# A change to a kernel

A Trainium2 kernel in raw Bass. Each change is traced through the code before it is run; then its result is given, and at the end why.

## The inputs

From the reference program:

~~~python
D_MODEL = 1024
BATCH = 1
SEQ = 1024
DEPTH = 1
DEC_BATCH = 1
DEC_SEQ = 32
PAST_LEN = 128
CHUNK = 64
HEAD_DIM = 64
CONV_DIM = 256
CONV_K = 3
FOX_HEADS = 8
FOX_DIM = FOX_HEADS * HEAD_DIM
MEM_HEADS = 4
MEM_DIM = MEM_HEADS * HEAD_DIM
N_MEM = 256
MIX_DIM = CONV_DIM + FOX_DIM + MEM_DIM
IN_COLS = 3 * CONV_DIM + 3 * FOX_DIM + FOX_HEADS + MEM_DIM
D_FF = 2816
Q_BLOCK = 128
EPS = 1e-6
F32 = jnp.float32
kernel_name = 'hybrid_streaming_conv_fox_memory_step'
_drawn_inputs = setup_inputs
def setup_inputs(seed: int = 0) -> dict:
    key = jax.random.key(seed)
    ks = jax.random.split(key, 32)
    def nrm(k, shape, scale=1.0):
        return jax.random.normal(k, shape, F32) * scale
    def gain(k, n):
        return 1.0 + 0.02 * jax.random.normal(k, (DEPTH, n), F32)
    return {
        'x_prompt': nrm(ks[0], (BATCH, SEQ, D_MODEL)),
        'x_sample': nrm(ks[1], (DEC_BATCH, DEC_SEQ, D_MODEL)),
        'cache_fox_k': nrm(ks[2], (DEPTH, DEC_BATCH, PAST_LEN, FOX_HEADS, HEAD_DIM)),
        'cache_fox_v': nrm(ks[3], (DEPTH, DEC_BATCH, PAST_LEN, FOX_HEADS, HEAD_DIM)),
        'cache_fox_logf': jax.nn.log_sigmoid(2.0 + nrm(ks[4], (DEPTH, DEC_BATCH, PAST_LEN, FOX_HEADS), 0.5)),
        'state_conv': nrm(ks[5], (DEPTH, DEC_BATCH, CONV_K - 1, CONV_DIM)),
        'cache_mem_k': nrm(ks[6], (DEPTH, DEC_BATCH, N_MEM, MEM_HEADS, HEAD_DIM)),
        'cache_mem_v': nrm(ks[7], (DEPTH, DEC_BATCH, N_MEM, MEM_HEADS, HEAD_DIM)),
        'mem_prompt': nrm(ks[8], (BATCH, N_MEM, D_MODEL)),
        'norm_ffn1': gain(ks[9], D_MODEL),
        'w_ffn1_gate': nrm(ks[10], (DEPTH, D_MODEL, D_FF), D_MODEL ** -0.5),
        'w_ffn1_up': nrm(ks[11], (DEPTH, D_MODEL, D_FF), D_MODEL ** -0.5),
        'w_ffn1_down': nrm(ks[12], (DEPTH, D_FF, D_MODEL), D_FF ** -0.5),
        'norm_mix': gain(ks[13], D_MODEL),
        'w_in': nrm(ks[14], (DEPTH, D_MODEL, IN_COLS), D_MODEL ** -0.5),
        'b_forget': 2.0 + nrm(ks[15], (DEPTH, FOX_HEADS), 0.5),
        'conv_w': nrm(ks[16], (DEPTH, CONV_K, CONV_DIM), CONV_K ** -0.5),
        'conv_b': nrm(ks[17], (DEPTH, CONV_DIM), 0.02),
        'q_norm_fox': gain(ks[18], HEAD_DIM),
        'k_norm_fox': gain(ks[19], HEAD_DIM),
        'q_norm_mem': gain(ks[20], HEAD_DIM),
        'k_norm_mem': gain(ks[21], HEAD_DIM),
        'norm_mem': gain(ks[22], D_MODEL),
        'w_mem_kv': nrm(ks[23], (DEPTH, D_MODEL, 2 * MEM_DIM), D_MODEL ** -0.5),
        'w_out': nrm(ks[24], (DEPTH, MIX_DIM, D_MODEL), MIX_DIM ** -0.5),
        'norm_ffn2': gain(ks[25], D_MODEL),
        'w_ffn2_gate': nrm(ks[26], (DEPTH, D_MODEL, D_FF), D_MODEL ** -0.5),
        'w_ffn2_up': nrm(ks[27], (DEPTH, D_MODEL, D_FF), D_MODEL ** -0.5),
        'w_ffn2_down': nrm(ks[28], (DEPTH, D_FF, D_MODEL), D_FF ** -0.5),
        'norm_final': gain(ks[29], D_MODEL),
    }
def setup_inputs(seed=0):
    import zlib
    import numpy as np
    out = dict(_drawn_inputs(seed))
    spreads = {}
    factors = {'cache_fox_logf': 33.176,
     'norm_ffn1': 4.687,
     'conv_b': 34.477,
     'q_norm_fox': 48.733,
     'k_norm_fox': 7.917,
     'q_norm_mem': 8.0,
     'k_norm_mem': 11.071,
     'norm_mem': 2.786,
     'norm_ffn2': 7.963,
     'norm_final': 8.569,
     'state_conv': 3.53}
    for name, (base, spread) in spreads.items():
        noise = np.random.default_rng([zlib.crc32(name.encode()), seed]).standard_normal(out[name].shape)
        drawn = base * np.exp(spread * noise) if base else spread * noise
        out[name] = __import__('jax').numpy.asarray(drawn.astype(out[name].dtype))
    for name, factor in factors.items():
        out[name] = (out[name] * factor).astype(out[name].dtype)
    return out
~~~

## The kernel

This version passes the check below. Parts that the changes do not touch are left out, as marked.

~~~python
import concourse.bass as bass
import concourse.mybir as mybir
from concourse.alu_op_type import AluOpType as ALU
from contextlib import ExitStack, nullcontext
F32 = mybir.dt.float32
F32R = mybir.dt.float32r
BF16 = mybir.dt.bfloat16
ACT = mybir.ActivationFunctionType
AX = mybir.AxisListType
P = 128
EPS = 1e-6
MASKED = -1e30
EXP_LN_SET = "natural_log_exp_and_others"
SILU_SET = "silu_and_others"
def hybrid_step(nc, i, o):
    D = i["x_prompt"].shape[2]
# ... lines 17 to 26 left out
    T = SEQ + DEC
# ... lines 28 to 33 left out
    PT = SEQ // P
    NF = DFF // (2 * P)
    HALF, QC = T // 2, T // 4
# ... lines 37 to 44 left out
    with ctx:
        def sb(name, shape, dt=F32, scope=ctx):
            return scope.enter_context(nc.sbuf_tensor(name, shape, dt))
        def sem(name):
            return ctx.enter_context(nc.semaphore(name))
        PS = ctx.enter_context(nc.psum_tensor("banks", [P, 8 * 512], F32))
        def bank(b, n, rows=P):
            return PS[0:rows, 512 * b:512 * b + n]
# ... lines 53 to 75 left out
        g1 = ExitStack()
        HH1 = sb("hforms1_hi", [P, 7, 4, QC], F32R, g1)
        HL1 = sb("hforms1_lo", [P, 7, 4, QC], F32R, g1)
        HH0 = sb("hforms0_hi", [P, 7, 4, QC], F32R, g1)
        HL0 = sb("hforms0_lo", [P, 7, 4, QC], F32R, g1)
        HH, HL = (HH0, HH1), (HL0, HL1)
        FT = sb("hforms_f32", [P, 2, 8, QC], F32, g1)
        nr = sb("ffn_rstd", [P, T], F32, g1)
        xst = sb("x_again", [P, 2, HALF], F32, g1)
        SS = sb("w_sums", [P, 4, 4 * P], F32, g1)
        wxh = sb("w_more_hi", [P, 2, 4 * P], F32R, g1)
        wxl = sb("w_more_lo", [P, 2, 4 * P], F32R, g1)
        ge = ExitStack()
        sb("beside_first_sums", [P, 64], F32, ge)
        SSE = sb("first_w_sums", [P, 4, 4 * P], F32, ge)
        nre = sb("first_rstd", [P, HALF], F32, ge)
        ge.close()
# ... lines 93 to 99 stand in the diff
        KS1 = sb("k_hi_twice", [P, PAIR, KEYS], F32R, ax)
        KS2 = sb("k_lo_and_one", [P, PAIR, KEYS], F32R, ax)
        VO = sb("v_and_ones", [P, NT + 1, PAIR, P], F32, ax)
        ktok = sb("k_by_token", [P, NT, P], F32, ax)
        ax.close()
        xT = sb("xT", [P, KT, T])
        g2 = ExitStack()
        xtokb = sb("x_by_token_b", [P, NT - 5, D], F32, g2)
        g2.close()
        g2 = ExitStack()
        sq2 = sb("ffn_squares", [P, 2, KT, QC], F32, g2)
        sb("rest_of_forms1", [P, 14 * 4 * QC - KT * T - 2 * KT * QC], F32, g2)
        g3 = ExitStack()
        xtoka = sb("x_by_token_a", [P, 5, D], F32, g3)
# ... lines 114 to 162 left out
        PRT = sb("probsT", [P, 4, 512], F32, xs)
# ... lines 164 to 192 left out
        FFN = semaphores("ffn", "gate_loaded up_loaded gate_sums up_sums gate_hi up_hi gate_lo up_lo gate_sums_lo "
                         "up_sums_lo gate_done up_done gate_m1 up_m1 gate_c up_c silu prod stored forms forms_hi forms_lo "
                         "spilled0 spilled1 again back act_loaded0 act_loaded1 act_loaded2 act_loaded3 act_hi act_lo "
                         "wd_loaded0 wd_loaded1 wd_loaded2 wd_loaded3 wd_hi wd_lo down_done down_out resid")
# ... lines 197 to 213 left out
        NG = len(ATTEND)
# ... lines 215 to 222 left out
        def split3(eng, out, w_hi, w_lo, x_hi, x_lo, first, last, added=False):
# ... lines 224 to 231 left out
        SUMS_IN = {"fox": {n: n - 1 for n in range(1, 7)}, "mem": {n: n - 1 for n in range(1, 5)}}
# ... lines 233 to 283 left out
        BLOCKS = {k: key_blocks(k) for k in ("fox", "mem")}
# ... lines 285 to 288 left out
        SBANK = [2, 3, 6]
# ... lines 290 to 296 left out
        NPROJ = {k: len(PROJ[k]) for k in PROJ}
        NSQ = {k: len(NORMED[k]) for k in PROJ}
        NRM = {k: nrm_count(k, NSQ[k] - 1) for k in PROJ}
        NV = {"fox": 3, "mem": 1}
        NTT = {k: len(TT[k]) for k in TT}
        NB = {k: len(BLOCKS[k]) for k in BLOCKS}
# ... lines 303 to 315 left out
        def sums_before(n, c):
            return 3 * sum(x < c for x in DVE_SUMS[n])
        TOK_BANK = [3, 4, 5, 7]
        OBANK = [0, 1, 2, 3, 4, 5, 6, 7]
        def out_bank(c, d):
# ... lines 321 to 327 stand in the diff
        RUNS = [(n, p, zs) for n in range(2)
                for p, zs in [(p, (0,)) for p in range(LEAD)] + [(p, (0, 1)) for p in range(LEAD, NF)] +
                             [(p, (1,)) for p in range(LEAD)]]
        NU, NS = NF + LEAD, 2 * NF
        FORMS_AT = [4 * kk + 2 for kk in range(4)]
        FORMS_LO_AT = [4 * kk + 4 for kk in range(4)]
        STEP0 = [sum(len(r[2]) for r in RUNS[:u]) for u in range(2 * NU)]
        LAST = [STEP0[u] + len(RUNS[u][2]) - 1 for u in range(2 * NU)]
        def products(n):
            r = []
            for u in range(NU * n, NU * n + NU):
                zs = RUNS[u][2]
                for which in ("gate", "up"):
                    for x, z in enumerate(zs):
                        b0 = 3 * x if len(zs) == 2 or which == "gate" else 3
                        r.append((which, u, STEP0[u] + x, z, b0, x == 0, x == len(zs) - 1))
# ... lines 344 to 383 left out
        def _(sp):
            def load_x(c):
                for t in XG[c]:
                    s, n = TILES[t]
                    src = xp[s:s + n, :] if t < PT else xsm[:, :]
                    sp.dma_start(x_tokens(t, n), src).then_inc(x0[f"loaded{c}"], 16)
# ... lines 390 to 403 left out
            def store_act(s):
# ... lines 405 to 407 left out
                sp.wait_ge(FFN["prod"], 4 * s + 4)
                sp.dma_start(act_rows[2 * p:2 * p + 2, :, HALF * z:HALF * z + HALF].rearrange("j p n -> p j n"),
                             actf[:, :, :].rearrange("p (j c) n -> p j (c n)", j=2)).then_inc(FFN["stored"], 16)
# ... lines 411 to 413 left out
            def second_half(n, kk):
                sp.wait_ge(FFN["spilled1"], 16 * n + 16)
                if kk:
                    sp.wait_ge(FFN["forms"], 6 * (8 * n + 4 + kk - 1) + 2)
# ... lines 418 to 499 left out
            def load_mixer(v):
                kind, it = MIXER[v]
                src = {"conv": [(w_in, U0), (w_in, C0), (w_in, B0)], "fox": [(w_in, Q0), (w_in, K0), (w_in, V0)],
# ... lines 503 to 553 left out
            def store_tokens(g):
# ... lines 555 to 557 left out
                last = 3 if kind == "fox" else 1
                sp.wait_ge(A["tcopied"], upto(NTT, g) + last)
                dst = o[f"{kind}_k_prompt"][0, 0].rearrange("(t p) h d -> p t (h d)", p=P)
                sp.dma_start(dst[:, :, c:c + P], ktok[:, 0:nt, :]).then_inc(A["stored"], 16)
                if kind == "fox":
                    dst = o["fox_k_sample"][0, 0].rearrange("p h d -> p (h d)")
                    sp.dma_start(dst[:, c:c + P], ktok[0:DEC, PT, :]).then_inc(A["stored"], 16)
                sp.wait_ge(A["tcopied"], upto(NTT, g + 1))
                dst = o[f"{kind}_v_prompt"][0, 0].rearrange("(t p) h d -> p t (h d)", p=P)
# ... lines 567 to 634 left out
            for t in range(NT):
                s, n = TILES[t]
                sp.wait_ge(fin["dve"], f_done(t))
                dst = o["y_prompt"][0][s:s + n, :] if t < PT else o["y_sample"][0]
# ... lines 639 to 644 left out
        def _(pool):
# ... lines 646 to 711 left out
            pool.wait_ge(CONVS["stored"], 32 * ITER["conv"])
# ... lines 713 to 728 left out
        def _(act):
            def x_copy(t):
                s, n = TILES[t]
                for h in range(2 if t in XG[2] else 1):
                    act.wait_ge(x0["turned"], 2 * t + h + 1)
                    act.activation(xT[:, 4 * h:4 * h + 4, s:s + n],
                                   bank(XBANK[t] + h, 512).rearrange("p (k n) -> p k n", k=4)[:, :, 0:n],
                                   ACT.Copy).then_inc(x0["copied_hi" if h else "copied_lo"], 1)
            def norm_squares(n, c, ready, ks=(0, KT)):
                s, w = CHUNKS[c]
                ready(c)
                if c - 1 in DVE_SUMS[n]:
                    act.wait_ge(NORM[n]["sums"], sums_before(n, c))
# ... lines 742 to 751 left out
            def first_rough(n):
                N, w = NORM[n], CHUNKS[0][1]
                act.wait_ge(N["mean"], 1)
                act.activation(nsum[:, 0:w], bank(DBANK[0], w), ACT.Copy).then_inc(N["taken"], 1)
# ... lines 756 to 762 left out
            def norm_hi(n, c, ks):
                N = NORM[n]
                s, w = CHUNKS[c]
                for k in ks:
                    act.wait_ge(N["dve"], 11 * c + 3 + k + 1)
                    act.activation(hh[:, k, s:s + w], hf[:, k % 4, 0:w], ACT.Copy).then_inc(N["hi"], 1)
# ... lines 769 to 778 left out
            def part_hi(which, u, part):
                f = FFN
                G, before = (GSLOT, 0) if which == "gate" else (USLOT, 4)
                r = raw[:, :, :].rearrange("p a (h n) -> p (a h) n", n=4 * P)
                q, n = ((0, 1), (1, 2), (3, 1), (4, 2), (6, 1))[part]
                if part in (1, 3):
                    act.wait_ge(f[f"{which}_sums"], 4 * u + (3 if part == 1 else 4))
                    src = sums_of(which, u)[:, 0:2, :] if part == 1 else sums_of(which, u)[:, 2:4, :]
                else:
                    act.wait_ge(f[f"{which}_loaded"], 32 * u + 32)
                    at = before + {0: 0, 2: 1, 4: 3}[part]
                    src = r[:, at:at + 1, :]
                if part < 2 and u % NU:
                    act.wait_ge(f[f"{which}_done"], 7 * LAST[u - 1] + q + n)
                elif part >= 2 and which == "gate" and u % NU:
                    act.wait_ge(f["up_done"], 7 * LAST[u - 1] + q + n)
# ... lines 795 to 817 stand in the diff
                m = 8 * n + 4 * z + kk
                act.wait_ge(f["forms"], 6 * m + 6)
                if z:
                    act.wait_ge(f["spilled0"], 16 * n + 16)
                    act.wait_ge(f["spilled1"], 16 * n + 16)
                elif n and kk == 0:
                    act.wait_ge(OUT["done"], 3 * KT)
                act.activation(HH[z][:, :, kk, :], FT[:, m % 2, 0:7, :], ACT.Copy).then_inc(f["forms_hi"], 1)
            def half_squares(n, c, ready):
                ready(c)
                s = QC * c
                act.activation(squares_of(n, c), xT[:, :, s:s + QC], ACT.Square).then_inc(FNORM["squares"], 1)
            def half_rough(n, c):
                N = FNORM
                act.wait_ge(N["mean"], 4 * n + c + 1)
                rough(N["rough"], 8 * n + 2 * c, bank(4 + c, QC), squares_of(n, c)[:, 5, :])
            def act_hi(n, z, p):
# ... lines 835 to 839 left out
                elif p == 0:
                    act.wait_ge(f["up_done"], 7 * (NS * n + NS - LEAD))
                elif p == 7:
                    act.wait_ge(f["stored"], 16 * (NS * n + NS))
                act.activation(acts(p)[:, 0, :, :], astg[:, m % 4, :, :], ACT.Copy).then_inc(f["act_hi"], 1)
            def wd_hi(n, g, p):
# ... lines 846 to 848 left out
                if NF * g + p < 4:
                    act.wait_ge(f["gate_done"], 7 * (NS * n + NS))
                    if p:
                        act.wait_ge(f["up_done"], 7 * (NS * n + NS) - (0, 3, 1, 0)[p])
                else:
                    act.wait_ge(f["down_done"], e - 3)
                act.activation(whi[:, e % 4, :], raw[:, e % 4, :], ACT.Copy).then_inc(f["wd_hi"], 1)
            def ffn(n, ready, weights_free, more_free):
# ... lines 857 to 865 left out
                if n == 0:
# ... lines 867 to 869 left out
                    part_hi("gate", u0, 3)
# ... lines 871 to 873 left out
                forms_hi(n, 0, 0)
                if n:
                    part_hi("gate", u0, 2)
                half_squares(n, 2, ready)
                forms_hi(n, 0, 1)
                if n:
                    part_hi("gate", u0, 3)
                half_squares(n, 3, ready)
                forms_hi(n, 0, 2)
                forms_hi(n, 0, 3)
                more_free()
                part_hi("gate", u0, 4)
                half_rough(n, 2)
                half_rough(n, 3)
                nc.scalar.preload_act_table_set(SILU_SET)
# ... lines 889 to 911 stand in the diff
                if n == 0:
                    nc.scalar.preload_act_table_set(EXP_LN_SET)
                for k in range(1, 4 * NF):
                    g, p = divmod(k, NF)
                    if n == 0 and (g, p) == (2, 6):
# ... lines 917 to 933 left out
            def conv_hi(it, b):
# ... lines 935 to 939 left out
                act.activation(whi[:, w_slot(it, b), :], raw[:, b, :], ACT.Copy).then_inc(W["hi"], 1)
# ... lines 941 to 943 left out
            def conv_step(it):
                L = CONVS
                for p, (s, w, sh, c) in enumerate(CPIECES):
                    col = s - CHUNKS[c][0] + 512 * cbank(it, 3 * c)
                    act.wait_ge(L["proj"], 9 * it + 3 * c + 1)
                    act.activation(cu[:, s:s + w], PS[:, col:col + w], ACT.Copy).then_inc(L["act"], 1)
# ... lines 950 to 962 left out
            def w_out_hi(b):
                act.wait_ge(OUT[f"loaded{b % 4}"], 16 * (b // 4) + 16)
                if b < 4:
                    act.wait_ge(A["proj"], upto(NPROJ, NG))
                    act.activation(whi[:, b, :], raw[:, b, :], ACT.Copy).then_inc(OUT["hi"], 1)
                else:
                    act.wait_ge(A["pv"], upto(NB, NG))
                    act.activation(woh[:, b - 4, :], raw[:, b - 4, :], ACT.Copy).then_inc(OUT["hi"], 1)
            def mix_hi(b):
                if b < KT - 1:
                    act.wait_ge(MIX[f"loaded{b % 3}"], 16 * (b // 3) + 16)
                    src = mst[:, b % 3, :]
                else:
                    act.wait_ge(A["mixed"], 18 * NG)
                    src = mixf[:, :]
                act.activation(hh[:, b, :], src, ACT.Copy).then_inc(MIX["hi"], 1)
            def attend(g):
                kind, it = ATTEND[g]
                proj0, sq0, nrm0, tt0, b0 = (upto(n, g) for n in (NPROJ, NSQ, NRM, NTT, NB))
                def head_rough(m):
                    w = span(kind, NORMED[kind][m])[1]
                    n = sq0 + m
                    act.wait_ge(A["sums"], n + 1)
                    rough(A["rough"], 2 * n, bank(6 + m % 2, w), hr0[:, m % 2, 0:w])
                def past_keys():
# ... lines 988 to 990 left out
                    act.activation(kT[:, at:at + n], bank(0, n), ACT.Copy).then_inc(A["past"], 1)
# ... lines 992 to 1006 left out
                def tokens(q):
# ... lines 1008 to 1010 left out
                    src = PS[0:n, 512 * b + at:512 * b + at + nt * P].rearrange("p (t n) -> p t n", t=nt)
# ... lines 1012 to 1029 left out
                def exps(n):
# ... lines 1031 to 1034 left out
                    dst = PRT[0:kr, (b0 + n) % 4, 0:w]
                    src = bank(SBANK[n % 3], w, kr)
# ... lines 1037 to 1098 left out
                last = g == NG - 1
# ... lines 1100 to 1148 left out
        def _(dve):
# ... lines 1150 to 1155 left out
            def rstd(sem_, at, ms, r0, r):
                dve.scalar_tensor_tensor(r, ms, EPS, r0, ALU.add, ALU.mult).then_inc(sem_, 1)
                dve.wait_ge(sem_, at + 1)
                dve.scalar_tensor_tensor(r, r, -0.5, r0, ALU.mult, ALU.mult).then_inc(sem_, 1)
                dve.wait_ge(sem_, at + 2)
                dve.scalar_tensor_tensor(r, r, 1.5, r0, ALU.add, ALU.mult).then_inc(sem_, 1)
                dve.wait_ge(sem_, at + 3)
            def chunk_sums(n, c):
                N, w = NORM[n], CHUNKS[c][1]
                dve.wait_ge(N["squares"], c + 1)
                for st, half in enumerate((4, 2)):
                    if st:
                        dve.wait_ge(N["sums"], 3 * c + st)
                    dve.tensor_tensor(nsq[:, 0:half, 0:w], nsq[:, 0:half, 0:w], nsq[:, half:2 * half, 0:w],
                                      ALU.add).then_inc(N["sums"], 1)
                dve.wait_ge(N["sums"], 3 * c + 2)
# ... lines 1172 to 1174 left out
                dve.tensor_tensor(nsum[:, 0:w], nsq[:, 0, 0:w], nsq[:, 1, 0:w], ALU.add).then_inc(N["sums"], 1)
# ... lines 1176 to 1182 left out
            def norm_chunk(n, c):
# ... lines 1184 to 1191 left out
                for k in range(KT):
                    if KT * c + k >= 4:
                        dve.wait_ge(N["lo"], KT * c + k - 3)
                    dve.scalar_tensor_tensor(hf[:, k % 4, 0:w], xT[:, k, s:s + w], gain[:, n, k:k + 1],
                                             nrm[:, 0:w], ALU.mult, ALU.mult).then_inc(N["dve"], 1)
# ... lines 1197 to 1200 left out
            def sums(which, u, part):
                f, SS = FFN, sums_of(which, u)
                r = raw[:, :, :].rearrange("p a (h n) -> p (a h) n", n=4 * P)
                at = 0 if which == "gate" else 4
                A11, A12, A21, A22 = (r[:, at + q, :] for q in range(4))
                S = f[f"{which}_sums"]
                other, j = ("up", u - 1) if which == "gate" else ("gate", u)
                if part == 0:
                    dve.wait_ge(f[f"{which}_loaded"], 32 * u + 32)
                    if j >= 0:
                        dve.wait_ge(f[f"{other}_hi"], 5 * j + 4)
                        dve.wait_ge(f[f"{other}_sums_lo"], 2 * j + 2)
                    dve.tensor_tensor(SS[:, 1, :], A21, A22, ALU.add).then_inc(S, 1)
                    dve.tensor_tensor(SS[:, 2, :], A11, A21, ALU.subtract).then_inc(S, 1)
                else:
                    dve.wait_ge(S, 4 * u + 1)
                    dve.tensor_tensor(SS[:, 0, :], SS[:, 1, :], A11, ALU.subtract).then_inc(S, 1)
                    dve.wait_ge(S, 4 * u + 3)
                    dve.tensor_tensor(SS[:, 3, :], A12, SS[:, 0, :], ALU.subtract).then_inc(S, 1)
            def part_lo(which, u, part):
                f, SS = FFN, sums_of(which, u)
                quad, q = ((0, 0), (1, 3), (3, 6))[part]
                slot = (GSLOT if which == "gate" else USLOT)[q]
                r = raw[:, :, :].rearrange("p a (h n) -> p (a h) n", n=4 * P)
                at = quad + (0 if which == "gate" else 4)
                dve.wait_ge(f[f"{which}_hi"], 5 * u + (1, 3, 5)[part])
                dve.tensor_tensor(slots(wlo, wxl, slot, 1), r[:, at:at + 1, :],
                                   slots(whi, wxh, slot, 1).bitcast(F32), ALU.subtract).then_inc(f[f"{which}_lo"], 1)
            def sums_lo(which, u, part):
                f, SS = FFN, sums_of(which, u)
                slot = (GSLOT if which == "gate" else USLOT)[1 + 3 * part]
                dve.wait_ge(f[f"{which}_hi"], 5 * u + 2 + 2 * part)
                dve.wait_ge(f[f"{which}_sums"], 4 * u + 4)
                dve.tensor_tensor(slots(wlo, wxl, slot, 2), SS[:, 2 * part:2 * part + 2, :],
                                  slots(whi, wxh, slot, 2).bitcast(F32), ALU.subtract)\
# ... lines 1236 to 1278 stand in the diff
                at = 3 * (2 * n + c)
                dve.wait_ge(N["squares"], 4 * n + c + 1)
                dve.tensor_tensor(q[:, 0:4, :], q[:, 0:4, :], q[:, 4:8, :], ALU.add).then_inc(N["sums"], 1)
                dve.wait_ge(N["sums"], at + 1)
                dve.tensor_tensor(q[:, 0:2, :], q[:, 0:2, :], q[:, 2:4, :], ALU.add).then_inc(N["sums"], 1)
                dve.wait_ge(N["sums"], at + 2)
                dve.tensor_tensor(q[:, 4, :], q[:, 0, :], q[:, 1, :], ALU.add).then_inc(N["sums"], 1)
            def half_rstd(n, c):
                N = FNORM
                s = QC * c
# ... lines 1289 to 1291 left out
                rstd(N["dve"], 12 * n + 3 * c, bank(4 + c, QC), squares_of(n, c)[:, 5, :], rstd_of(n, s, QC))
            def forms_normed(n, z, kk, a):
                f = FFN
                m = 8 * n + 4 * z + kk
                s = HALF * z
                q = FT[:, m % 2]
                if a == 0:
                    if m >= 2:
                        dve.wait_ge(f["forms_hi"], m - 1)
                        dve.wait_ge(f["forms_lo"], m - 1)
                    dve.wait_ge(FNORM["dve"], 12 * n + 6 * z + 6)
                    if z:
                        dve.wait_ge(f["again"], 16 * (4 * n + kk + 1))
                first, last = ((0, 7), (3, 5))[a]
                k = kk + 4 * a
                x = xst[:, a, :] if z else xT[:, k, 0:HALF]
                dve.scalar_tensor_tensor(q[:, first:last + 1:last - first, :], x.rearrange("p (h n) -> p h n", h=2),
                                         gain[:, 2 * n, k:k + 1],
                                         rstd_of(n, s, HALF).rearrange("p (h n) -> p h n", h=2),
                                         ALU.mult, ALU.mult).then_inc(f["forms"], 1)
# ... lines 1312 to 1329 left out
            def forms_lo(n, z, kk, qs=(0, 7)):
                f = FFN
                m = 8 * n + 4 * z + kk
                dve.wait_ge(f["forms_hi"], m + 1)
# ... lines 1334 to 1360 left out
            def add_down(n, g):
# ... lines 1362 to 1365 left out
                for e in range(8):
# ... lines 1367 to 1372 left out
                    dve.scalar_tensor_tensor(xT[:, d, s:s + QC], bank(DBANK[e], QC), 0.5, xT[:, d, s:s + QC],
                                             ALU.mult, ALU.add).then_inc(f["resid"], 1)
            def ffn(n, ready):
# ... lines 1376 to 1382 left out
                if n == 0:
                    half_sums(n, 0)
                    half_sums(n, 1)
                    part_lo("gate", u0, 0)
                    sums_lo("gate", u0, 0)
# ... lines 1388 to 1391 left out
                if n:
                    forms(n, 0, 0)
                    out_resid(2 * KT + 4, 2 * KT + 5)
                    part_lo("gate", u0, 0)
                    sums_lo("gate", u0, 0)
                    out_resid(2 * KT + 5, 3 * KT)
                four_forms(n)
                for w, (which, u, s, z, b0, first, last) in enumerate(PRODUCTS[n]):
                    nxt = next_run(which, u)
                    if first:
# ... lines 1402 to 1434 stand in the diff
                    if w in FORMS_AT:
                        forms_sums(n, 1, FORMS_AT.index(w), 0)
                        forms_sums(n, 1, FORMS_AT.index(w), 1)
                for p in range(1, NF):
# ... lines 1439 to 1455 left out
            dve.tensor_scalar(hgain[:, 4:5], hgain[:, 0:1], SCALE, None, ALU.mult).then_inc(s_smallc, 1)
            dve.tensor_scalar(hgain[:, 5:6], hgain[:, 2:3], SCALE, None, ALU.mult).then_inc(s_smallc, 1)
# ... lines 1458 to 1462 left out
            def forget_sums():
# ... lines 1464 to 1472 left out
                dve.tensor_scalar(FN[:, :], FC[:, :], -1.0, None, ALU.mult).then_inc(fg["dve"], 1)
# ... lines 1474 to 1484 left out
            def conv_step(it):
                L = CONVS
                for p, (s, w, sh, c) in enumerate(CPIECES):
# ... lines 1488 to 1495 left out
                    if p == 0 and it:
                        dve.wait_ge(L["stored"], 32 * it)
                        dve.wait_ge(MIX["stored"], 16 * it)
# ... lines 1499 to 1509 left out
                    dve.tensor_tensor(mixf[:, s:s + w], cacc[:, s:s + w], proj(2), ALU.mult).then_inc(L["dve"], 1)
            for it in range(ITER["conv"]):
                conv_step(it)
            for c, (s, w) in enumerate(CHUNKS):
                dve.wait_ge(fg["proj"], c + 1)
                dve.tensor_scalar(fz[:, s:s + w], bank(5 + c, w, FH), bfor[:, 0:1], None, ALU.add).then_inc(fg["dve"], 1)
            dve.wait_ge(fg["dve"], 3)
            dve.scalar_tensor_tensor(fe[:, :], fz[:, :], -1.0, fz[:, :], ALU.mult, ALU.max).then_inc(fg["dve"], 1)
            dve.wait_ge(fg["past"], 1)
            dve.tensor_copy(FL[:, SEQ:SEQ + PAST], bank(1, PAST, FH)).then_inc(fg["dve"], 1)
# ... lines 1520 to 1527 left out
            def mix_lo(b):
                src = mst[:, b % 3, :] if b < KT - 1 else mixf[:, :]
                dve.wait_ge(MIX["hi"], b + 1)
                dve.tensor_tensor(hl[:, b, :], src, hh[:, b, :].bitcast(F32), ALU.subtract).then_inc(MIX["lo"], 1)
            def attend(g):
                kind, it = ATTEND[g]
                proj0, sq0, nrm0, b0 = (upto(n, g) for n in (NPROJ, NSQ, NRM, NB))
                dst = {"q": qT, "k": kT}
# ... lines 1536 to 1624 left out
            for g in range(NG):
                if ATTEND[g] == ("mem", 0):
                    dve.wait_ge(mp["act"], 2)
                    dve.tensor_scalar(tiny[:, 2:4], tiny[:, 0:2], 1.0 / D, None, ALU.mult).then_inc(mp["dve"], 1)
# ... lines 1629 to 1640 left out
            for r, tiles in enumerate(FRUNS):
# ... lines 1642 to 1647 left out
                for x, t in enumerate(tiles):
# ... lines 1649 to 1651 left out
                    dve.scalar_tensor_tensor(raw[0:n, t % 3, :], bank(FBANK[t % 4], D, n), f_cols(r, 4)[0:n, x:x + 1],
                                             raw[0:n, 3, :], ALU.mult, ALU.mult).then_inc(fin["dve"], 1)
        @block.tensor
        def _(pe):
# ... lines 1656 to 1668 left out
            def norm_mean(n, c):
# ... lines 1670 to 1677 left out
                pe.wait_ge(NORM[n]["sums"], sums_before(n, c) + 3)
                pe.matmul(bank(MBANK + c, w), onesD[:, :], nsum[:, 0:w], start=True, stop=True).then_inc(NORM[n]["mean"], 1)
            def product(b, block, x_hi, x_lo, s, w, fresh=None, steps=range(KT), between=lambda: None):
                for k in steps:
# ... lines 1682 to 1687 left out
                    mm = split3(pe, bank(b, w), whi[:, block, ks], wlo[:, block, ks], x_hi[:, k, s:s + w],
                                x_lo[:, k, s:s + w], k == 0, k == KT - 1)
                return mm
            def half_mean(n, c):
# ... lines 1692 to 1694 left out
                for k in range(KT):
                    mm = pe.matmul(bank(4 + c, QC), onesD[:, :], q[:, k, :], start=k == 0, stop=k == KT - 1)
                mm.then_inc(N["mean"], 1)
            def half_mean_of_sum(n, c):
                N = FNORM
                pe.wait_ge(N["sums"], 3 * (2 * n + c) + 3)
                pe.matmul(bank(4 + c, QC), onesD[:, :], squares_of(n, c)[:, 4, :], start=True, stop=True)\
                  .then_inc(N["mean"], 1)
            def pair_product(n, which, u, s, z, b0, by_block):
                f = FFN
                G, D, C = GSLOT if which == "gate" else USLOT, f[f"{which}_done"], f[f"{which}_c"]
                old = earlier(which, s)
# ... lines 1707 to 1739 stand in the diff
            def down_group(n, g):
                f = FFN
                z, dh = GROUPS[g]
                mean_first = n == 0 and g == 3
                if mean_first:
                    w = CHUNKS[0][1]
                    pe.wait_ge(NORM[1]["sums"], 3)
                    pe.wait_ge(f["resid"], 17)
                    pe.matmul(bank(DBANK[0], w), onesD[:, :], nsum[:, 0:w], start=True, stop=True)\
                      .then_inc(NORM[1]["mean"], 1)
                for p in range(NF):
# ... lines 1751 to 1755 left out
                    for j in range(2):
                        first, last = p == 0 and j == 0, p == NF - 1 and j == 1
                        for x in (1, 2, 3, 4, 5, 6, 7, 0) if first and mean_first else range(8):
                            d, c = x // 2, x % 2
                            if first and g:
                                pe.wait_ge(f["resid"], 32 * n + 8 * g - 7 + x)
                                if mean_first and x == 0:
                                    pe.wait_ge(NORM[1]["taken"], 1)
# ... lines 1764 to 1774 stand in the diff
                            if last and x < 7:
                                mm.then_inc(f["down_out"], 1)
                    mm.then_inc(f["down_done"], 1)
            def ffn(n):
                for w, (which, u, s, z, b0, first, last) in enumerate(PRODUCTS[n]):
                    pair_product(n, which, u, s, z, b0, w == 0)
# ... lines 1781 to 1791 left out
            def forget_gates():
# ... lines 1793 to 1801 left out
                pe.transpose(bank(1, PAST, FH), pastl[:, :], ident[:, :]).then_inc(fg["past"], 1)
# ... lines 1803 to 1836 left out
            def attend(g):
                kind, it = ATTEND[g]
                proj0, sq0, nrm0, tt0, b0 = (upto(n, g) for n in (NPROJ, NSQ, NRM, NTT, NB))
                v = ITER["conv"] + g
                x = {("mem", "k"): (memh, meml), ("mem", "v"): (memh, meml)}
                def head_sums(m):
# ... lines 1843 to 1850 left out
                    pe.matmul(bank(6 + m % 2, w), onesH[:, :], hsq[:, m % 2, 0:w], start=True, stop=True)\
                      .then_inc(A["sums"], 1)
# ... lines 1853 to 1858 left out
                def bank_free(n):
                    b = PBANK[kind][n]
                    if b in PBANK[kind][:n]:
                        pe.wait_ge(A["nrm"], nrm0 + nrm_count(kind, PBANK[kind].index(b)))
# ... lines 1863 to 1894 left out
                def scores(n):
# ... lines 1896 to 1911 left out
                    for c in range(0, w, 512):
                        cw = min(512, w - c)
# ... lines 1914 to 1944 left out
                def keyed(n):
                    j, kc, kr, vo, q0, w, ob, oc, first, last, diag = BLOCKS[kind][n]
# ... lines 1947 to 1954 left out
                    dst = PS[0:kr, at:at + w]
# ... lines 1956 to 1970 left out
                def weigh(n):
                    j, kc, kr, vo, q0, w, ob, oc, first, last, diag = BLOCKS[kind][n]
# ... lines 1973 to 1983 left out
                for n, (what, b, c) in enumerate(PROJ[kind]):
# ... lines 1985 to 1994 left out
                    sums = (lambda m=SUMS_IN[kind][n]: head_sums(m)) if n in SUMS_IN[kind] else (lambda: None)
# ... lines 1996 to 2119 left out
~~~

## The check

Each version is built for the chip and then run in the instruction-level simulator with its race detector on. The run must end, and the outputs must be finite and agree with the reference within bounds. A version can fail by a data race, a semaphore race, a deadlock, NaN or inf, wrong values, a read of memory that it has not written, or a refusal by the build. The simulator fills memory that was never written with NaN and refuses most reads of bytes that still belong to an earlier tile.

## Change 1, to the kernel above

~~~diff
--- before.py
+++ after.py
@@ -93,7 +93,7 @@
         gq = sb("silu_gate", [P, 2, 4, QC], F32, g1)
         actf = sb("act_f32", [P, 4, QC], F32, g1)
         ca = sb("m1", [P, QC], F32, g1)
-        cw = sb("m1_m5", [P, QC], F32, g1)
+        c5 = sb("m5", [P, QC], F32, g1)
         cu2 = sb("m1_m6", [P, QC], F32, g1)
         g1.close()
         ax = ExitStack()
@@ -321,7 +321,8 @@
             return OBANK[d % 4 if c == 2 else d]
         GSLOT = [0, 1, 2, 3, 4, 5, 6]
         USLOT = [7, 8, 9, 3, 4, 5, 6]
-        CHAIN = [0, 1, 2, 0, 1, 2, 1]
+        CHAIN = [0, 0, 2, 1, 0, 2, 0]
+        ORDER = [0, 2, 1, 3, 4, 5, 6]
         XG = [(0, 1, 2), (3, 4), (5, 6, 7, 8)]
         XBANK = [0, 2, 0, 2, 0, 2, 0, 2, 0]
         LEAD = 8
@@ -795,23 +796,23 @@
                 elif part >= 2 and which == "up":
                     act.wait_ge(f["gate_done"], 7 * LAST[u] + q + n)
                 act.activation(slots(whi, wxh, G[q], n), src, ACT.Copy).then_inc(f[f"{which}_hi"], 1)
-            def first_copy(which, s, b0):
+            def copy(which, s, b0, step):
                 f = FFN
-                act.wait_ge(f[f"{which}_done"], 7 * s + 1)
+                dst, b = ((ca, 0), (c5, 2), (cu2, 0))[step]
+                act.wait_ge(f[f"{which}_done"], 7 * s + step + 1)
                 before = FLAT[FLAT.index((which, s)) - 1] if FLAT.index((which, s)) else None
                 if before:
-                    act.wait_ge(f[before[0] + "_c"], 5 * before[1] + 5)
-                act.activation(ca[:, :], bank(b0, QC), ACT.Copy).then_inc(f[f"{which}_m1"], 1)
-            def silu_11(s, b0):
+                    act.wait_ge(f[before[0] + "_c"], 3 * before[1] + step + 1)
+                act.activation(dst[:, :], bank(b0 + b, QC), ACT.Copy).then_inc(f[f"{which}_m1"], 1)
+            def silu(s, q, b0=None):
                 f = FFN
-                act.wait_ge(f["gate_done"], 7 * s + 4)
-                if s >= 2:
-                    act.wait_ge(f["prod"], 4 * s - 4)
-                act.activation(gq[:, s % 2, 0, :], bank(b0, QC), ACT.Silu).then_inc(f["silu"], 1)
-            def silu_rest(s):
-                f = FFN
-                for q in (3, 1, 2):
-                    act.wait_ge(f["gate_c"], 5 * s + {3: 3, 1: 4, 2: 5}[q])
+                if q == 2:
+                    act.wait_ge(f["gate_done"], 7 * s + 7)
+                    if s >= 2:
+                        act.wait_ge(f["prod"], 4 * s - 4)
+                    act.activation(gq[:, s % 2, 2, :], bank(b0, QC), ACT.Silu).then_inc(f["silu"], 1)
+                else:
+                    act.wait_ge(f["gate_c"], 3 * s + {0: 1, 3: 2, 1: 3}[q])
                     act.activation(gq[:, s % 2, q, :], gq[:, s % 2, q, :], ACT.Silu).then_inc(f["silu"], 1)
             def forms_hi(n, z, kk):
                 f = FFN
@@ -889,23 +890,27 @@
                 gate_before = None
                 for w, (which, u, s, z, b0, first, last) in enumerate(PRODUCTS[n]):
                     nxt = next_run(which, u)
-                    first_copy(which, s, b0)
                     if gate_before is not None:
-                        silu_rest(gate_before)
-                    gate_before = s if which == "gate" else None
+                        silu(gate_before[0], 1)
+                        silu(*gate_before)
+                    gate_before = (s, 2, b0) if which == "gate" else None
+                    copy(which, s, b0, 0)
                     if nxt and first:
                         part_hi(*nxt, 0)
-                    if nxt and first and not last:
-                        part_hi(*nxt, 1)
-                    if which == "gate":
-                        silu_11(s, b0)
-                    if nxt and first and last:
+                    copy(which, s, b0, 1)
+                    copy(which, s, b0, 2)
+                    if w - 1 in FORMS_AT:
+                        forms_hi(n, 1, FORMS_AT.index(w - 1))
+                    if nxt and first:
                         part_hi(*nxt, 1)
                     if nxt and last:
-                        for part in (2, 3, 4):
-                            part_hi(*nxt, part)
-                    if w in FORMS_AT:
-                        forms_hi(n, 1, FORMS_AT.index(w))
+                        part_hi(*nxt, 2)
+                    if which == "gate":
+                        silu(s, 0)
+                        silu(s, 3)
+                    if nxt and last:
+                        part_hi(*nxt, 3)
+                        part_hi(*nxt, 4)
                     if w == len(PRODUCTS[n]) - 1:
                         wd_hi(n, 0, 0)
                         act_hi(n, 0, 0)
@@ -1236,43 +1241,27 @@
                    .then_inc(f[f"{which}_sums_lo"], 1)
             def combine(which, s, b0, step):
                 f = FFN
-                C, D = f[f"{which}_c"], f[f"{which}_done"]
-                X, Y, Z = (bank(b0 + b, QC) for b in range(3))
+                C = f[f"{which}_c"]
                 out = gq[:, s % 2] if which == "gate" else actf
+                src, b, q = ((ca, 1, 0), (c5, 0, 3), (cu2, 2, 1))[step]
                 if step == 0:
-                    dve.wait_ge(f[f"{which}_m1"], s + 1)
-                    dve.wait_ge(D, 7 * s + 2)
-                    dve.tensor_tensor(cu2[:, :], ca[:, :], Y, ALU.add).then_inc(C, 1)
-                elif step == 1:
-                    dve.wait_ge(D, 7 * s + 3)
-                    dve.tensor_tensor(cw[:, :], ca[:, :], Z, ALU.add).then_inc(C, 1)
-                elif step == 2:
                     if which == "up" and s:
                         dve.wait_ge(f["stored"], 16 * s)
                     elif which == "gate" and s >= 2:
                         dve.wait_ge(f["prod"], 4 * s - 4)
-                    dve.wait_ge(D, 7 * s + 5)
-                    dve.wait_ge(C, 5 * s + 2)
-                    dve.tensor_tensor(out[:, 3, :], cw[:, :], Y, ALU.add).then_inc(C, 1)
-                elif step == 3:
-                    dve.wait_ge(D, 7 * s + 6)
-                    dve.wait_ge(C, 5 * s + 1)
-                    dve.tensor_tensor(out[:, 1, :], cu2[:, :], Z, ALU.add).then_inc(C, 1)
-                else:
-                    dve.wait_ge(D, 7 * s + 7)
-                    dve.tensor_tensor(out[:, 2, :], ca[:, :], Y, ALU.add).then_inc(C, 1)
+                dve.wait_ge(f[f"{which}_m1"], 3 * s + step + 1)
+                dve.wait_ge(f[f"{which}_done"], 7 * s + step + 4)
+                dve.tensor_tensor(out[:, q, :], src[:, :], bank(b0 + b, QC), ALU.add).then_inc(C, 1)
             def multiply(s, b0, q):
                 f = FFN
-                if q == 0:
-                    if s:
-                        dve.wait_ge(f["stored"], 16 * s)
-                    dve.wait_ge(f["silu"], 4 * s + 1)
-                    dve.wait_ge(f["up_done"], 7 * s + 4)
-                    dve.tensor_tensor(actf[:, 0, :], gq[:, s % 2, 0, :], bank(b0, QC), ALU.mult).then_inc(f["prod"], 1)
-                    return
-                dve.wait_ge(f["silu"], 4 * s + 4)
-                dve.wait_ge(f["up_c"], 5 * s + {3: 3, 1: 4, 2: 5}[q])
-                dve.tensor_tensor(actf[:, q, :], actf[:, q, :], gq[:, s % 2, q, :], ALU.mult).then_inc(f["prod"], 1)
+                dve.wait_ge(f["silu"], 4 * s + {0: 1, 3: 2, 1: 3, 2: 4}[q])
+                if q == 2:
+                    dve.wait_ge(f["up_done"], 7 * s + 7)
+                    src = bank(b0, QC)
+                else:
+                    dve.wait_ge(f["up_c"], 3 * s + {0: 1, 3: 2, 1: 3}[q])
+                    src = actf[:, q, :]
+                dve.tensor_tensor(actf[:, q, :], src, gq[:, s % 2, q, :], ALU.mult).then_inc(f["prod"], 1)
             def half_sums(n, c):
                 N = FNORM
                 q = squares_of(n, c)
@@ -1402,33 +1391,34 @@
                         part_lo(which, u, 1)
                         sums_lo(which, u, 1)
                         part_lo(which, u, 2)
-                    combine(which, s, b0, 0)
-                    combine(which, s, b0, 1)
                     if nxt and first:
                         sums(*nxt, 0)
+                        sums(*nxt, 1)
+                    combine(which, s, b0, 0)
                     if which == "up":
                         multiply(s, b0, 0)
-                    if nxt and first:
-                        sums(*nxt, 1)
                     if w == len(PRODUCTS[n]) - 1:
                         act_lo(n, 0, 0)
                     if w in FORMS_LO_AT:
                         forms_lo(n, 1, FORMS_LO_AT.index(w), (0, 3))
                     if w in FORMS_AT:
                         forms_normed(n, 1, FORMS_AT.index(w), 0)
-                    combine(which, s, b0, 2)
+                    combine(which, s, b0, 1)
                     if w in FORMS_LO_AT:
                         forms_lo(n, 1, FORMS_LO_AT.index(w), (3, 7))
                     if w in FORMS_AT:
                         forms_normed(n, 1, FORMS_AT.index(w), 1)
-                    combine(which, s, b0, 3)
+                    if which == "up":
+                        multiply(s, b0, 3)
                     if nxt and first:
                         part_lo(*nxt, 0)
+                    combine(which, s, b0, 2)
+                    if which == "up":
+                        multiply(s, b0, 1)
+                    if nxt and first:
                         sums_lo(*nxt, 0)
-                    combine(which, s, b0, 4)
                     if which == "up":
-                        for q in (3, 1, 2):
-                            multiply(s, b0, q)
+                        multiply(s, b0, 2)
                     if w == 0:
                         half_rstd(n, 2)
                         half_rstd(n, 3)
@@ -1707,33 +1697,33 @@
                 def ready(q):
                     if q in (0, 3, 6):
                         pe.wait_ge(f[f"{which}_lo"], 3 * u + 1 + q // 3)
-                    elif q in (1, 4):
+                    elif q in (2, 4):
                         pe.wait_ge(f[f"{which}_sums_lo"], 2 * u + 1 + q // 4)
                     if old and q == 0:
-                        pe.wait_ge(f["silu" if old[0] == "gate" else "prod"], 4 * old[2] + 1)
-                    if old and q in (1, 2):
-                        pe.wait_ge(f[old[0] + "_c"], 5 * old[2] + (5, 4)[q - 1])
-                    if q == 3:
-                        pe.wait_ge(f[f"{which}_m1"], s + 1)
-                    if q in (4, 5, 6):
-                        pe.wait_ge(C, 5 * s + q - 3)
+                        pe.wait_ge(f["silu" if old[0] == "gate" else "prod"], 4 * old[2] + 4)
+                    if old and q == 2:
+                        pe.wait_ge(f[old[0] + "_c"], 3 * old[2] + 3)
+                    if q in (1, 4):
+                        pe.wait_ge(f[f"{which}_m1"], 3 * s + (1 if q == 1 else 3))
+                    if q == 6:
+                        pe.wait_ge(C, 3 * s + 2)
                 def part(q, kk):
                     w_hi, w_lo = slots(whi, wxh, G[q], 1), slots(wlo, wxl, G[q], 1)
                     pe.wait_ge(f["forms_lo"], 8 * n + 4 * z + kk + 1)
                     ks = slice(kk * P, (kk + 1) * P)
                     mm = split3(pe, bank(b0 + CHAIN[q], QC), w_hi[:, 0, ks], w_lo[:, 0, ks], HH[z][:, q, kk, :],
-                                HL[z][:, q, kk, :], q < 3 and kk == 0, kk == 3, q >= 3)
+                                HL[z][:, q, kk, :], q in (0, 2, 3) and kk == 0, kk == 3, q not in (0, 2, 3))
                     if kk == 3:
                         mm.then_inc(D, 1)
                 if by_block:
-                    for q in range(3):
+                    for q in ORDER[:2]:
                         ready(q)
                     for kk in range(4):
-                        for q in range(3):
+                        for q in ORDER[:2]:
                             part(q, kk)
                         if kk in (0, 1):
                             half_mean(n, kk + 2)
-                for q in range(3 if by_block else 0, 7):
+                for q in ORDER[2 if by_block else 0:]:
                     ready(q)
                     for kk in range(4):
                         part(q, kk)
@@ -1764,11 +1754,11 @@
                             elif first and x == 0:
                                 pe.wait_ge(FNORM["dve"], 12 * n + 12)
                                 pe.wait_ge(f["silu"], 4 * (NS * n + NS))
-                                pe.wait_ge(f["gate_c"], 5 * (NS * n + NS))
+                                pe.wait_ge(f["gate_c"], 3 * (NS * n + NS))
                             elif first and x == 5:
-                                pe.wait_ge(f["prod"], 4 * (NS * n + NS) - 3)
+                                pe.wait_ge(f["prod"], 4 * (NS * n + NS))
                             elif first and x in (6, 7):
-                                pe.wait_ge(f["up_c"], 5 * (NS * n + NS) - (0, 1)[x - 6])
+                                pe.wait_ge(f["up_c"], 3 * (NS * n + NS))
                             ws = slice(512 * j + d * P, 512 * j + d * P + P)
                             mm = split3(pe, bank(DBANK[x], QC), whi[:, e % 4, ws], wlo[:, e % 4, ws],
                                         a[:, 0, j, QC * c:QC * c + QC], a[:, 1, j, QC * c:QC * c + QC], first, last)
~~~

### Trace

1. Hunks in order.
- Allocation: `cw` becomes `c5`, same shape `[P, QC]`.
- Tables: `CHAIN = [0, 0, 2, 1, 0, 2, 0]`, new `ORDER = [0, 2, 1, 3, 4, 5, 6]`.
- ACT: `copy` fills `ca`, `c5`, `cu2` from banks b0, b0+2, b0; `*_m1` counts 3 per step. `silu` handles q 0, 3, 1 in place and q 2 from PSUM.
- ACT loop: reordered copies, `part_hi`, `forms_hi` (one step later) and silus.
- DVE: `combine` has 3 steps (`*_c` counts 3), `multiply` takes q 2 from PSUM.
- DVE loop: `sums` moved ahead of the combines, the rest interleaved.
- PE: `ready`, start flags and block order. Down groups: waits rescaled.

2. Algebra, old. Banks X, Y, Z held M0, M1, M2. Outputs: out0 = M0+M3, out3 = M0+M2+M1+M4, out1 = M0+M1+M2+M5, out2 = M0+M1+M4+M6.
New, in `ORDER`: q0 gives bank0 = M0; q2 gives bank2 = M2; q1 gives bank0 = M0+M1; q3 gives bank1 = M3; q4 gives bank0 = M0+M1+M4; q5 gives bank2 = M2+M5; q6 gives bank0 = M0+M1+M4+M6.
The copies are ca = M0, c5 = M2, cu2 = M0+M1. Sums: ca+bank1 = M0+M3; c5+bank0 = M0+M1+M2+M4; cu2+bank2 = M0+M1+M2+M5; bank0 alone = out2. All four match the old forms.

3. Start flags: `q in (0, 2, 3) and kk == 0` starts banks 0, 2, 1 once each. The Trainium skill (PSUM) says the starting matmul clears the written bits of its own bank only, so q3's start in bank1 leaves bank0's sum accumulable. The body of `split3` is left out; its `added` argument is used for q1 just as it was for q3.

4. Do `done` counts still name the right product? Counts 1..7 now stand for q0, q2, q1, q3, q4, q5, q6. `copy` waits 7s+1 (M0), 7s+2 (M2), 7s+3 (M0+M1): right. `combine` waits 7s+4, +5, +6: M3, M4, M5. `part_hi` waits `q + n`: part 0 gets 1 (q0), part 1 gets 3 (both q1 and q2), parts 2, 3, 4 get 4, 6, 7. The swap lies inside part 1's pair, so slot reuse holds. `wd_hi` offsets (0, 3, 1, 0) mean counts 4 and 6, untouched by the swap.

5. Is any bank written while it is read, within a step?
- q1 adds to bank0 after `m1 >= 3s+1`, when copy 0 has completed.
- q4 waits `3s+3`, covering copies 1 and 2; that also frees bank2 for q5.
- q6 waits `C >= 3s+2`, so combine 1's read of bank0 is over.
- DVE reads bank0 only after done 7s+5, which q4 reached only after copy 2. ACT's silu of bank0 waits 7s+7, behind combine 1. DVE and ACT therefore do not meet there.
- Bank1 has one reader (combine 0), and bank2 is read by combine 2 after copy 1.

6. Across steps on the same banks: q0 waits `silu` or `prod` at `4*old+4`. For gate, silu q3 needed `gate_c` 3s+2, so combine 1 is included. For up, multiply q3 waited `up_c` 3s+2. q2 waits old `_c` 3s+3, freeing bank2; this wait precedes q3 on PE and so covers bank1 too. The body of `earlier` is left out and unchanged.

7. Weight readiness: `ready(2)` waits `sums_lo` 2u+1 and now runs before q1, whose slot is written by the same two-slot instruction. q5 follows q4's 2u+2. In the first block, q0 and q2 go through `ready` and then run by kk beside means in banks 6 and 7: no clash with banks 0 and 2. Up s=0 uses 3, 5, then 4; banks 4 and 5 were read for rstd before the forms that PE waits on.

8. Staging buffers. Is `ca` overwritten early? `before_c >= 3*sb + step + 1` matches combine 0 on ca, 1 on c5, 2 on cu2. DVE reads wait `m1` 3s+step+1. For s=0 gate there is no `before`; for s=0 up it is gate 0 with 1, 2, 3.

9. `gq` and `actf`: combine 0 for gate waits `prod >= 4s-4`, meaning steps through s-2 are finished; s=2 waits 4. Later combines follow that wait on DVE, and silu q2 repeats it on ACT. For up, combine 0 waits `stored >= 16*s` before any of actf's four parts is touched, multiply q2 included. The store waits `prod` 4s+4. Silu order is 0, 3, 1, 2, equal to the map {0:1, 3:2, 1:3, 2:4}. In-place multiplies wait `up_c`, so no same-engine read comes early.

10. Legality: DVE multiply q2 has one PSUM input and `gq` in SBUF; combines likewise. Outputs are fp32 in SBUF. This is allowed.

11. Deadlock over one step w. `part_hi` waits show that the next run alternates: shared up slots wait `gate_done`, so gate u leads to up u.
- DVE w starts with `part_lo` 1, 2, needing ACT's part 4 of w-1. That needs q6 of w-1, hence combine 1 of w-1: earlier on DVE.
- `sums(*nxt, 0)` waits `other_hi` 5j+4 (ACT w-1) and `other_sums_lo` 2j+2, issued just before on DVE. No loop.
- ACT w: silu 1 and 2 of the preceding gate need only that gate; copies need PE counts 1 to 3, which need no combine of w. `part_hi(*nxt, 1)` needs `sums` 4u+3, now at DVE's front. `part_hi` 2 needs q3, and q3 needs only `lo`.
- A two-half run, gate z=0 then z=1: silu 1 and 2 of z=0 sit at the start of z=1, and up z=0 needs `silu` 4s+4 for its bank: available.
- DVE multiply q2 needs silu 4, issued at ACT's start of the up step in a single-half run.

12. `forms_hi` moved to w = 3, 7, 11, 15. It needs DVE's `forms_sums` ending w-1. `forms_lo` at 4, 8, 12, 16 follows, and z=1 is first used at w=17. In w=16 `forms_lo` precedes combine 1, and its ACT side is in w=15. No cycle.

13. SP: `stored` is awaited earlier on DVE (combine 0 rather than combine 2 or multiply 0). The DVE work formerly ahead of it included combines 0, 1 and `sums(*nxt, 0)`; the latter is still ahead. SP's load waits are left out.

14. End of phase: the last up uses banks 3, 4, 5. Old wait values tie x=5 to the first bank, 6 to the middle, 7 to the third. New waits: `prod` all for x=5 (multiply q2 reads it), `up_c` all for 6 and 7; x=0 takes `silu` all and `gate_c` 3 per step. `act_lo(n, 0, 0)` needs ACT after the three copies, which need no later DVE work; PE's q6 then gets combine 1. It closes.

15. Forecast: no fault is found. The riskiest new access is combine 1's read of bank b0 between q4 and q6, closed by `pe.wait_ge(C, 3 * s + 2)`. Residual doubt sits in unseen loads and helpers. The version should pass.

Verdict before the run: it passes the check (chance of passing: 88 in 100).

### Result

The version passed the check. It also gave the right result on a Trainium2 chip.

## Why change 1 passed

A near version failed with a data race:

~~~text
RaceCondition: Single-core race (core 0)
READ(w_more_hi) without proper synchronization with prior op WRITE(w_more_hi) which is Activation instruction #39, but this READ is only synchronized with Activation instructions through #38.
Prior Instruction I-1417 : ACT Activation wait:S[ffn_up_sums]>=3 out=[dt.float32r@w_more_hi_set:[[1024, 128], [1, 1024]]] in=[dt.float32@w_sums_set:[[2048, 128], [1, 1024]], 0, 1, 0] func=ActivationFunctionType.Copy  update:S[ffn_up_hi]++1
[cut]
~~~

From that version to this one:

~~~diff
--- before.py
+++ after.py
@@ -1698,5 +1698,5 @@
                     if q in (0, 3, 6):
                         pe.wait_ge(f[f"{which}_lo"], 3 * u + 1 + q // 3)
-                    elif q in (1, 4):
+                    elif q in (2, 4):
                         pe.wait_ge(f[f"{which}_sums_lo"], 2 * u + 1 + q // 4)
                     if old and q == 0:
~~~

`ORDER = [0, 2, 1, 3, 4, 5, 6]` makes the tensor engine run product 2 before product 1. The weight slots of both are filled together: `part_hi` part 1 copies two slots in one instruction, and `sums_lo` part 0 writes both low slots after waiting for `5 * u + 2` on `hi`. The wait on `sums_lo` must therefore stand before whichever product comes first. `elif q in (2, 4):` puts it before product 2, and product 1 follows in the same queue.

The near version kept `elif q in (1, 4):`, so the only weight wait ahead of product 2 was product 0's, `lo` at 3u + 1. That implies `hi` at 5u + 1, one increment short. The message shows this gap: Activation #39 waits for `ffn_up_sums` >= 3, writes 1024 elements per partition (two slots) of `w_more_hi` and increments `ffn_up_hi`, while the reader is ordered only through #38. The wait value is that of part 1 with u = 0. The reader is not named, but the code leaves up product 2: product 1 kept its own `sums_lo` wait, and the one changed line adds a wait ahead of product 2. Its slot is `USLOT[2]` = 9. `slots` is not printed, but the message shows the two-slot write that starts at `USLOT[1]` = 8 filling all of `w_more_hi`, so slot 9 lies in it.

The rule comes from the code and the message: a read of what another engine wrote, with no barrier between, needs a wait that covers its own writer.

The trace in hindsight. The forecast was right. Step 7 decided it: `ready(2)` takes the `sums_lo` wait at 2u + 1 ahead of product 1, whose slot the same instruction writes. Steps 5, 6 and 8 close the bank and staging-buffer reuse, and their counts hold on recount.

Step 11 is false in "q3 needs only `lo`". `part` also waits for `forms_lo`, and product 3 queues behind product 1, which waits for `m1` at 3s + 1. Neither needs a combine of that step, so no cycle results.

Step 12 is false for half of `forms_lo`: in w = 16 only the `(0, 3)` call precedes combine 1, and the `(3, 7)` call follows it. Combine 1 of w = 16 needs nothing from that call, and it is still issued before any DVE work of w = 17, so no cycle results.

Step 6 rests on the unprinted `earlier`, step 13 leaves out the load waits, and step 14 infers the bank mapping from old wait values. The pass settles these doubts for this run, and the chip result was right too.

To carry over. When products that share a multi-slot weight write are reordered, check that the wait on that write stands before the product that now reads first, and that the wait already taken does not stop one increment short of it.
